# A change to a kernel

A Trainium2 kernel in raw Bass. Each change is traced through the code before it is run; then its result is given, and at the end why.

## The inputs

From the reference program:

~~~python
D_MODEL = 1024
BATCH = 1
SEQ = 512
DEPTH = 2
BLOCK = 128
EPS = 1e-6
HEAD_DIM = 64
SB_HEADS = 8
SW_HEADS = 8
SW_KV_HEADS = 2
SW_GROUP = SW_HEADS // SW_KV_HEADS
WINDOW = 128
SB_WIDTH = SB_HEADS * HEAD_DIM
SW_Q_WIDTH = SW_HEADS * HEAD_DIM
SW_KV_WIDTH = SW_KV_HEADS * HEAD_DIM
EVEN_SPLITS = [SB_WIDTH, SB_WIDTH, SB_WIDTH, SW_Q_WIDTH, SW_KV_WIDTH, SW_KV_WIDTH]
EVEN_IN_WIDTH = sum(EVEN_SPLITS)
EVEN_OUT_WIDTH = SB_WIDTH + SW_Q_WIDTH
REL_BUCKETS = 32
REL_MAX_DIST = 128
MLA_HEADS = 16
MLA_NOPE_DIM = 64
MLA_ROPE_DIM = 32
MLA_V_DIM = 64
MLA_Q_RANK = 384
MLA_KV_RANK = 256
MLA_DOWN_WIDTH = MLA_Q_RANK + MLA_KV_RANK + MLA_ROPE_DIM
ROPE_THETA = 10000.0
FFN_HIDDEN = -(-8 * D_MODEL // (3 * 256)) * 256
N_EVEN = (DEPTH + 1) // 2
N_ODD = DEPTH // 2
F32 = jnp.float32
DEPTH_2 = 1
MIX_DIM = D_MODEL
RWKV_HEADS = 8
RWKV_HEAD_DIM = 64
RWKV_DIM = RWKV_HEADS * RWKV_HEAD_DIM
LORA_W = 64
LORA_A = 64
LORA_G = 128
DIFF_HEADS = 4
DIFF_HEAD_DIM = 64
Q_BLOCK = 128
def setup_inputs(seed=0):
    out = dict(first_inputs(seed))
    for name, value in second_inputs(seed + 1).items():
        if name != "x":
            out[name + "_2"] = value
    return out
def setup_inputs(seed=0):
    import zlib
    import numpy as np
    out = dict(_drawn_inputs(seed))
    spreads = {}
    factors = {'even_sinks': 2.958,
     'mla_q_norm': 8.0,
     'mla_kv_norm': 7.014,
     'k_k_2': 8.0,
     'ln_x_b_2': 5.959,
     'lambda_q1_2': 4.301,
     'lambda_k1_2': 4.157,
     'lambda_q2_2': 5.789,
     'conv_b_2': 3.486}
    for name, (base, spread) in spreads.items():
        noise = np.random.default_rng([zlib.crc32(name.encode()), seed]).standard_normal(out[name].shape)
        drawn = base * np.exp(spread * noise) if base else spread * noise
        out[name] = __import__('jax').numpy.asarray(drawn.astype(out[name].dtype))
    for name, factor in factors.items():
        out[name] = (out[name] * factor).astype(out[name].dtype)
    return out
~~~

## The kernel

This version passes the check below. Parts that the changes do not touch are left out, as marked.

~~~python
from contextlib import ExitStack
import math
import numpy as np
import concourse.bass as bass
from concourse import mybir
F32 = mybir.dt.float32
F32R = mybir.dt.float32r
BF16 = mybir.dt.bfloat16
I32 = mybir.dt.int32
ACT = mybir.ActivationFunctionType
ALU = mybir.AluOpType
AX = mybir.AxisListType
P = 128
SEQ = 512
D = 1024
KT = D // P
ST = SEQ // P
# ... lines 18 to 37 left out
        at = sum(c.shape[1] for c in cols)
# ... lines 39 to 82 left out
VECTORS = [("attn_norm", 16), ("ffn_norm", 16), ("final_norm", 8), ("ln_attn_pre_2", 8), ("ln_attn_post_2", 8),
# ... lines 84 to 87 left out
def units_of(stages, d):
    units = []
    def rows(w, k0, kt, n0, n):
        return w[k0 * P:(k0 + kt) * P, n0:n0 + n].rearrange("(t p) n -> p t n", p=P)
    def linear(stage, w, total, width=256, kt=KT):
        for n0 in range(0, total, width):
            units.append((stage, rows(w, 0, kt, n0, min(width, total - n0))))
    def ffn(stage, gate, up, down):
        for n0 in range(0, HID, 256):
            units.append((stage + "_up", rows(gate, 0, KT, n0, 256)))
            units.append((stage + "_up", rows(up, 0, KT, n0, 256)))
        for k0 in range(0, HT, 2):
            units.append((stage + "_down", rows(down, k0, 2, 0, D)))
    for s in stages:
        if s == "even":
            w = d["even_w_in"][0]
            linear("even_qkv", w[:, 0:1536], 1536)
            for k0 in (0, 4):
                units.append(("even_qb", rows(w, k0, 4, 1536, 512)))
            units.append(("even_kvb", rows(w, 0, KT, 2048, 256)))
# ... lines 108 to 111 left out
        if s == "mla":
            w = d["mla_w_down"][0]
            for n0, n in ((0, 256), (256, 256), (512, 160)):
                units.append(("mla_down", rows(w, 0, KT, n0, n)))
            for half in range(2):
                linear(f"mla_q{half}", d["mla_w_uq"][0][:, 768 * half:768 * (half + 1)], 768, 384, 3)
                units.append((f"mla_kv{half}", rows(d["mla_w_ukv"][0], 0, 2, 1024 * half, 1024)))
# ... lines 119 to 127 left out
    for n, (name, _) in enumerate(units):
# ... lines 129 to 135 left out
SQUARES = {"even": ST, "pre": 16}
LIN_TILES = {"even": 8 + 8 + 4 + 1 + 1 + 8, "mla": 6 + 2 * (8 + 4 + 4) + 8, "mix2": 8 + 8 + 14 + 8}
def build(nc, d, out, scratch, stages):
# ... lines 139 to 142 left out
    for n, (name, tiles) in enumerate(NORMS):
# ... lines 144 to 154 left out
    hid_base = {s: HT * i for i, s in enumerate(ffn_order)}
    with ExitStack() as ctx:
        def sb(name, shape, dt=F32):
            return ctx.enter_context(nc.sbuf_tensor(name, shape, dt))
        def sem(name):
            return ctx.enter_context(nc.semaphore(name))
        bank = [ctx.enter_context(nc.psum_tensor(f"bank{i}", [P, 512], F32)) for i in range(8)]
        nconst = d["const_cols"].shape[1]
        con = sb("con", [P, nconst])
        X = sb("X", [P, KT, SEQ])
# ... lines 165 to 172 left out
        identB = sb("identB", [P, P], BF16)
        masks = sb("masks", [P, 2, P], BF16)
        vec = sb("vec", [P, 3 * P])
        small = sb("small", [P, 200])
        ARENA = 101 * 256
        with nc.sbuf_tensor("under_arena", [P, ARENA], F32R) as under_arena:
            pass
        arena = sb("arena", [P, ARENA])
# ... lines 181 to 185 left out
        def region(n, *shape):
            a = arena[:, taken[0]:taken[0] + n]
            taken[0] += n
            assert taken[0] <= ARENA, taken[0] * 4
            if len(shape) == 2:
                return a.rearrange("p (a b) -> p a b", b=shape[1])
            if len(shape) == 3:
                return a.rearrange("p (a b c) -> p a b c", b=shape[1], c=shape[2])
            if len(shape) == 4:
                return a.rearrange("p (a b c e) -> p a b c e", b=shape[1], c=shape[2], e=shape[3])
            return a
# ... lines 197 to 212 left out
        turned = sem("turned")
# ... lines 214 to 219 left out
        winbias_ready = sem("winbias_ready")
# ... lines 221 to 225 left out
        sq_used = sem("sq_used")
# ... lines 227 to 244 left out
        lin_free = sem("lin_free")
# ... lines 246 to 270 left out
        at_t = sem("at_t")
        at_pt = sem("at_pt")
        at_o = sem("at_o")
        at_on = sem("at_on")
        ot_ready = sem("ot_ready")
        ot_turned = sem("ot_turned")
        ot_hi = sem("ot_hi")
        ot_lo = sem("ot_lo")
# ... lines 279 to 285 stand in the diff
        sb_ohi = sem("sb_ohi")
        sb_olo = sem("sb_olo")
        pos_loaded = sem("pos_loaded")
        rope_arg = sem("rope_arg")
        rope_ready = sem("rope_ready")
        alibi_loaded = sem("alibi_loaded")
        lam_prod = sem("lam_prod")
# ... lines 293 to 351 left out
        rstd = region(512)
        squares = arena[:, 0:1536].rearrange("p (a b) -> p a b", b=512)
        sq_acc = arena[:, 1536:2048]
        base0 = taken[0]
        taken[0] = base0
        xtok = region(4096, ST, D)
        vrow = region(3 * P, 3, P)
        taken[0] = base0
        Pb = region(3 * 512, 3, 512)
        PTb = region(2 * 512, 2, 512)
# ... lines 362 to 369 stand in the diff
        vb = region(ST * P, ST, P)
        otok_e = region(ST * 512, ST, 512)
        winbias = region(8 * 256, 8, 256)
        sb_at = taken[0]
        Sb = region(2 * 512, 2, 512)
        region(2048)
        SBL = [region(1280) for _ in range(3)] + [otok_e.rearrange("p a b -> p (a b)")[:, 0:1280]]
# ... lines 377 to 384 stand in the diff
        taken[0] = base0
        hid = region(HT * SEQ, HT, SEQ)
        sg = region(2 * 512, 2, 512)
        cv = region(4 * 512, 4, 512)
        gp, ut = cv[:, 0:2, :], cv[:, 2:4, :]
        fin_at = taken[0]
        Y2 = region(KT * SEQ, KT, SEQ)
# ... lines 392 to 394 left out
        gain_row = arena[:, fin_at:fin_at + D]
        fin = arena[:, fin_at + D:fin_at + D + ST * D].rearrange("p (a n) -> p a n", n=D)
# ... lines 397 to 400 left out
        vm = region(ST * 512, ST, 512)
        latent_at = taken[0]
        region(ST * D)
        PTm = arena[:, latent_at:latent_at + 4 * 512].rearrange("p (a b) -> p a b", b=512)
# ... lines 405 to 425 left out
        odt = rstd.rearrange("p (a b) -> p a b", b=P)
        KRr, KRk = rr, sgw
        KRrk = arena[:, base1:base1 + 8 * SEQ].rearrange("p (a t s) -> p a t s", a=2, t=4)
# ... lines 429 to 432 left out
        taken[0] = base0
# ... lines 434 to 452 left out
        S = region(512, 2, 4, CH)
        XTbd = [x.rearrange("p (a b) -> p a b", b=P) for x in (under_split[:, 4096:6144], late_xt)]
        Pn, U = (NS[:, i, 0:4 * CH].rearrange("p (a b) -> p a b", b=CH) for i in range(2))
        taken[0] = base0
# ... lines 457 to 459 left out
        taken[0] = base0
# ... lines 461 to 506 left out
        for half in range(2):
            ATT[f"mla{half}"] = dict(g0=24 * half, list=[(2 * p + e, i, tiles) for p in range(4)
                                                         for i, tiles in enumerate(causal_groups()) for e in range(2)])
# ... lines 510 to 512 left out
        ATT["diff"].update(g0=48, h0=0, list=[(h, i, tiles) for h in range(8)
                                              for i, tiles in enumerate(ATT["diff"]["groups"])])
# ... lines 515 to 544 left out
        down_base = {s: KT * i for i, s in enumerate(ffn_order)}
# ... lines 546 to 549 left out
        def x_ready(name, p):
            return {"even": (turned_out, 1 + p + 1), "ffn0": (lin_free, out_tiles("even") + p + 1),
                    "mla": (down_added, down_base["ffn0"] + p + 1), "ffn1": (lin_free, out_tiles("mla") + p + 1),
                    "pre": (down_added, down_base["ffn1"] + p + 1), "post": (lin_free, out_tiles("mix2") + p + 1),
# ... lines 554 to 575 left out
        def units_read():
# ... lines 577 to 579 left out
            for u, (stage, _) in enumerate(units):
# ... lines 581 to 606 left out
            slot = 5 + pp if pp < 3 else pp - 4
            return XH[:, slot, :], XL[:, slot, :]
        LATENT_OUT = (4, 5, 6, 7, 3, 0, 1, 2)
        SCORE = (0, 1, 2, 7)
        def banded_keys(n):
            pair, i = divmod(n, 4)
            tiles = min(i + 1, 2)
# ... lines 614 to 619 stand in the diff
        def by_key_head(x, tiles):
            return x[:, 0:2 * P * tiles].rearrange("p (k s) -> p k s", k=2)
        def chunk(n):
            return slice(n * CH, (n + 1) * CH)
        def base_of(h):
            return 64 * (h % 2)
        def side(h):
            return slice(CH * h, CH * (h + 1))
        def quarter(q):
            return slice(BL * q, BL * (q + 1))
        def pairs(x):
            return x.rearrange("p (a b) -> p a b", a=4)
        def compact(b, at=0):
# ... lines 633 to 648 left out
        SBANK = {0: (0, 0), 1: (1, 0), 3: (1, 384), 2: (2, 0)}
        SBSET = ((4, 5, 6), (0, 1, 2))
# ... lines 651 to 655 left out
        def _(sp):
# ... lines 657 to 692 left out
            def half_unit(half):
                rows = slice(KT // 2 * half, KT // 2 * (half + 1))
                return w_raw[:, 0, 1024 * half:1024 * (half + 1)].rearrange("p (t n) -> p t n", n=256), units[0][1][:, rows, :]
# ... lines 696 to 705 left out
            while u < NU:
                stage = units[u][0]
                if stage.endswith("_up"):
# ... lines 709 to 711 left out
                    with sp.Fori(1, HT // 2) as i:
                        for c, w in enumerate((gate, up)):
# ... lines 714 to 735 left out
            for t in range(ST):
                rows = slice(P * t, P * (t + 1))
                for n in range(2):
                    if t == ST - 1 and n == 1:
# ... lines 740 to 742 left out
                    cols = slice(512 * n, 512 * (n + 1))
                    sp.dma_start(out[0][rows, cols], fin[:, t, cols]).then_inc(stored, 16)
            sp.wait_ge(stored, 16 * 2 * ST)
        @block.gpsimd
        def _(pool):
            links = [0]
            def link(ins):
                links[0] += 1
                ins.then_inc(pool_link, 1)
                pool.wait_ge(pool_link, links[0])
            def sum_squares(name):
                for k in range(tiles_of[name] - (name == "post")):
                    j = sq_base[name] + k
                    pool.wait_ge(sq_ready, j + 1)
                    if k == 0:
                        if norm_use[name]:
                            pool.wait_ge(ss_ready, norm_use[name])
                            pool.wait_ge(sq_used, summed(j))
                        pool.tensor_copy(sq_acc, squares[:, j % 3, :]).then_inc(sq_used, 1)
                    else:
                        pool.wait_ge(sq_used, summed(j))
# ... lines 764 to 776 stand in the diff
            for h in range(8):
                src = bass.AP(scratch.tensor, scratch.offset + 384 * h, [[1, P], [1, 256]])
                pool.dma_start(winrev[:, h, :], src).then_inc(bias_moved, 16)
            for n in range(16):
                lo = 256 - P * banded_keys(n)[2]
                weights = Pw[:, n % 4, :, lo:256]
                pool.wait_ge(wn_r, n + 1)
                pool.tensor_tensor(weights, weights, wrinv[:, n % 4, :].unsqueeze(2).broadcast_to([P, 2, 256 - lo]),
                                   ALU.mult).then_inc(wn_w, 1)
            for s in stages:
# ... lines 787 to 793 left out
                if s == "ffn2":
# ... lines 795 to 799 left out
                    for t in range(ST):
                        for n in range(2 if t < ST - 1 else 1):
# ... lines 802 to 808 left out
                if s == "mix2":
# ... lines 810 to 833 left out
                    for s in range(BL - 1):
# ... lines 835 to 840 left out
                        last = pool.tensor_tensor(to, to, fresh, ALU.subtract)
                        if s < BL - 2:
                            link(last)
                    last.then_inc(inv_solved, 1)
# ... lines 845 to 865 left out
                    def inner_rows(first, last):
                        for h in range(2):
                            m = pool.tensor_copy(Aq[quarter(2 * h), 4 * first:4 * last, :],
                                                 Ak[quarter(2 * h), 4 * first:4 * last, quarter(1)])
# ... lines 870 to 883 left out
        def _(act):
            links = [0]
            def link(ins):
                links[0] += 1
                ins.then_inc(act_link, 1)
                act.wait_ge(act_link, links[0])
            def exp_and_log():
                act.preload_act_table_set("natural_log_exp_and_others")
            def split(u):
# ... lines 893 to 897 left out
                for to, frm in split_pieces(u, w_raw, w_hi):
                    last = act.activation(to, frm, ACT.Copy)
                last.then_inc(w_hi_ready, 1)
            def square(j, src, scale):
                if j >= 3:
                    act.wait_ge(sq_used, summed(j - 2))
# ... lines 904 to 925 left out
            def turned_kept(k):
                act.wait_ge(turned, 10 + k + 1)
# ... lines 928 to 933 left out
            def reciprocal_root(name, to=rstd, eps=epsb[:, 0:1]):
# ... lines 935 to 937 left out
            def attention(name, between=lambda n: None):
# ... lines 939 to 948 left out
                for n, (h, gi, tiles) in enumerate(groups):
# ... lines 950 to 956 left out
                    for i, k0, nk, c in tiles:
                        last = act.activation(Pb[:, g % 3, c:c + P * nk], src[:, c:c + P * nk], ACT.Exp,
# ... lines 959 to 961 left out
                    last.then_inc(at_p, 1)
# ... lines 963 to 966 left out
            def latent_attention(half):
# ... lines 968 to 981 left out
                for n, (h, gi, tiles) in enumerate(groups):
# ... lines 983 to 987 left out
                    for i, k0, nk, c in tiles:
                        last = act.activation(Pm[:, g % 4, c:c + P * nk], src[:, c:c + P * nk], ACT.Exp,
                                              bias=negm[:, h % 2, i:i + 1], scale=qs[:, i:i + 1],
                                              accum_out=rsum[:, h % 2, i:i + 1])
                    last.then_inc(at_p, 1)
# ... lines 993 to 999 left out
            def banded_attention():
# ... lines 1001 to 1007 left out
                for n in range(16):
# ... lines 1009 to 1012 left out
                    for k in range(2):
                        last = act.activation(Pw[:, n % 4, k, lo:257], Sw[:, n % 2, k, lo:257], ACT.Exp, scale=-1.0,
                                              bias=wneg[:, n % 4, k:k + 1], accum_out=wsum[:, n % 4, k:k + 1])
                    last.then_inc(wn_p, 1)
# ... lines 1017 to 1030 left out
            def ln_part(h, piece):
                act.wait_ge(sb_z, 2 * h + piece + 1)
# ... lines 1033 to 1035 left out
                for b, lo, n in SBPIECE[piece]:
                    last = act.activation(SBL[h % 4][:, lo:lo + n], bank[SBSET[h % 2][b]][:, 0:n], ACT.Abs)
# ... lines 1038 to 1040 left out
            def stick_breaking():
                def weights(h, piece):
                    act.wait_ge(sb_sum, 2 * h + piece + 1)
                    for b, lo, n in SBPIECE[piece]:
                        last = act.activation(SBL[h % 4][:, lo:lo + n], bank[SBSET[h % 2][b]][:, 0:n], ACT.Exp)
                    last.then_inc(sb_w, 1)
# ... lines 1047 to 1197 left out
            def mla():
# ... lines 1199 to 1204 left out
                for k in range(3):
                    act.wait_ge(lin_free, L + k + 1)
                    square(sq_base["q"] + k, cq[:, k, :], 384.0 ** -0.5)
                split(down[2] + 1)
                for k in range(2):
                    act.wait_ge(lin_free, L + 3 + k + 1)
# ... lines 1211 to 1216 left out
                for half in range(2):
                    for u in tok_units(f"mla_q{half}"):
                        split(u + 1)
                        for t in range(4):
# ... lines 1221 to 1223 left out
                            if half == 0 and h == 0:
                                act.wait_ge(lin_free, L)
# ... lines 1226 to 1244 left out
            def mix2():
# ... lines 1246 to 1258 left out
                for u in rw:
                    if u > rw[1]:
                        split(u + 1)
                    for t in range(2):
                        j = 2 * (u - rw[0]) + t
                        act.wait_ge(lin_free, L + j + 1)
# ... lines 1265 to 1381 left out
        def _(dve):
            links = [0]
            def link(ins):
                links[0] += 1
                ins.then_inc(dve_link, 1)
                dve.wait_ge(dve_link, links[0])
            def split(u):
# ... lines 1389 to 1391 left out
                for (to, frm), (hi, _) in zip(split_pieces(u, w_raw, w_lo), split_pieces(u, w_raw, w_hi)):
                    last = dve.tensor_tensor(to, frm, hi.bitcast(F32), ALU.subtract)
                last.then_inc(w_lo_ready, 1)
# ... lines 1395 to 1402 left out
            def attention(name, between=lambda n: None):
# ... lines 1404 to 1406 left out
                def maxima(n):
# ... lines 1408 to 1415 left out
                    for i, k0, nk, c in tiles:
                        last = dve.tensor_reduce(rowmax[:, hh % 2, i:i + 1], src[:, c:c + P * nk], AX.X, ALU.max)
                    link(last)
# ... lines 1419 to 1442 left out
                def square_sum(h):
                    last = dve.tensor_reduce(ssd[:, 4 * (h // 2):4 * (h // 2) + 4], odt, AX.X, ALU.add)
                    if h == 7:
                        last.then_inc(sub_sum, 1)
                    else:
                        link(last)
                for n, (h, gi, tiles) in enumerate(groups):
# ... lines 1450 to 1493 left out
            def softplus(h, piece):
                dve.wait_ge(sb_ln, 2 * h + piece + 1)
                for b, lo, n in SBPIECE[piece]:
                    last = dve.scalar_tensor_tensor(SBL[h % 4][:, lo:lo + n], bank[SBSET[h % 2][b]][:, 0:n], 0.0,
                                                    SBL[h % 4][:, lo:lo + n], ALU.max, ALU.add)
                link(last)
            def two_parts(h, piece):
                if h >= 2:
                    dve.wait_ge(sb_sum, 2 * h - 3 + piece)
                lo, n = ((512, 768), (0, 512))[piece]
                at, to = sp_high[h % 2] + lo, sp_low[h % 2][1 - piece]
# ... lines 1505 to 1511 left out
            def stick_breaking():
                for h in range(2, 8):
                    for piece in range(2):
                        softplus(h, piece)
                        two_parts(h, piece)
# ... lines 1517 to 1519 left out
            def even():
                for f in range(KT):
                    dve.wait_ge(turned, f + 2)
# ... lines 1523 to 1535 left out
                for u in tok_units("even_qkv"):
                    split(u + 1)
                    j = u - first["even_qkv"]
                    if j == 0:
                        for t in range(ST):
                            dve.wait_ge(sq_ready, t + 1)
                            dve.tensor_scalar(sq_acc[:, P * t:P * (t + 1)], ident, xsq[:, t:t + 1], None, ALU.mult)\
                                .then_inc(sq_used, 1)
# ... lines 1544 to 1546 left out
                    if j >= 4:
                        for w in (2 * j - 8, 2 * j - 7):
                            dve.wait_ge(bias_turned, w + 2)
                            dve.tensor_scalar(winbias[:, 2 * w:2 * w + 2, :],
                                              bank[(4, 7)[w % 2]][:, :].rearrange("p (a b) -> p a b", b=256), -1.0, None,
                                              ALU.mult)\
                                .then_inc(winbias_ready, 1)
                    for t in range(2 if j < 4 else 4):
# ... lines 1555 to 1569 stand in the diff
                        L += 1
                    if j == 0:
                        dve.wait_ge(consts_loaded, 16)
                        dve.tensor_copy(identB[:, :], ident)
                        dve.tensor_copy(neg[:, 0, :], C("neg_suffix"))
                        dve.tensor_copy(neg[:, 1, :], C("neg_ones"))
                        dve.tensor_copy(masks[:, 0, :], C("mask_qk"))
                        dve.tensor_copy(masks[:, 1, :], C("mask_kq")).then_inc(setup_ready, 1)
# ... lines 1578 to 1599 left out
                for t in range(4):
                    dve.wait_ge(lin_ready, L + 1)
                    dve.tensor_tensor(qTb[:, t, :], bank[L % 4][:, :], rstd, ALU.mult).then_inc(lin_free, 1)
# ... lines 1603 to 1606 left out
                dve.tensor_tensor(kTb[0:64, 0, :], b[0:64, :], rstd[0:64, :], ALU.mult)
                dve.tensor_tensor(kTb[64:128, 1, :], b[64:128, :], rstd[64:128, :], ALU.mult).then_inc(lin_free, 1)
# ... lines 1609 to 1613 left out
                dve.tensor_tensor(flat, bank[KVB[1]][:, :], rstd, ALU.mult).then_inc(lin_free, 1)
# ... lines 1615 to 1617 left out
                dve.wait_ge(turned, 10)
# ... lines 1619 to 1622 left out
            def first_low(half):
                cols = slice(1024 * half, 1024 * (half + 1))
                m = dve.tensor_tensor(w_lo[:, 0, cols], w_raw[:, 0, cols], w_hi[:, 0, cols].bitcast(F32), ALU.subtract)
                m.then_inc(w_lo_ready if half else first_lo, 1)
            def residual(stage, L, name):
                for u in tok_units(stage):
                    split(u + 1)
                    for t in range(2):
# ... lines 1631 to 1637 left out
                        dve.tensor_tensor(X[:, n, :], X[:, n, :], bank[(L + n) % 4][:, :], ALU.add).then_inc(lin_free, 1)
# ... lines 1639 to 1648 left out
            def ffn(s):
# ... lines 1650 to 1662 left out
                def body(i):
                    for c in range(2):
                        dve.wait_ge(g_ready, i * 2 + (h0 + c + 1))
                        if s != "ffn2":
                            if not (isinstance(i, int) and i == 0 and h0 == 0):
                                dve.wait_ge(silu_done, i * 2 + h0)
                            dve.tensor_tensor(gp[:, c, :], bank[4 + c][:, :], rstd, ALU.mult).then_inc(g_out, 1)
                        else:
                            if not (isinstance(i, int) and i == 0):
                                dve.wait_ge(cv_act, i * 4)
                            dve.tensor_tensor(raw_u[:, c, :], bank[4 + c][:, :], rstd, ALU.mult).then_inc(g_out, 1)
# ... lines 1674 to 1680 left out
                    for c in range(2):
                        dve.wait_ge(u_ready, i * 2 + (h0 + c + 1))
                        to = ut if s != "ffn2" else raw_u[:, 2:4, :]
                        dve.tensor_tensor(to[:, c, :], bank[2 + c][:, :], rstd, ALU.mult).then_inc(u_out, 1)
# ... lines 1685 to 1747 left out
            def add_normed():
                dve.wait_ge(rstd_ready, norm_use["post"] + 1)
                dve.wait_ge(first_normed, KT)
                for k in range(KT):
                    dve.scalar_tensor_tensor(Y2[:, k, :], Y2[:, k, :], gain_of("post", k), rstd,
# ... lines 1753 to 1760 left out
            def sum_square(k):
# ... lines 1762 to 1765 left out
                if k == 1:
                    dve.wait_ge(ss_ready, norm_use["fpre"])
                    dve.tensor_tensor(sq_acc, squares[:, (j - 1) % 3, :], squares[:, j % 3, :], ALU.add).then_inc(sq_used, 2)
                else:
                    dve.wait_ge(sq_used, summed(j))
                    dve.tensor_tensor(sq_acc, sq_acc, squares[:, j % 3, :], ALU.add).then_inc(sq_used, 1)
            def last_norm():
                dve.wait_ge(side_loaded, 64)
                for t in range(ST):
# ... lines 1775 to 1778 left out
                    for n in range(2):
                        cols = slice(512 * n, 512 * (n + 1))
                        dve.scalar_tensor_tensor(fin[:, t, cols], bank[2 * t + n][:, :], frstd[:, t:t + 1],
                                                 gain_row[:, cols], ALU.mult, ALU.mult).then_inc(scaled_out, 1)
                o = feature_blocks(fin[:, ST - 1, 512:D])
                dve.wait_ge(scaled_out, KT + 2 * ST)
                dve.tensor_tensor(o, o, token_major(1, ST - 1), ALU.add).then_inc(normed_out, 1)
# ... lines 1786 to 1816 left out
            def latent_attention(half):
                A = ATT[f"mla{half}"]
                groups, g0 = A["list"], A["g0"]
                def maxima(n):
# ... lines 1821 to 1824 left out
                    for i, k0, nk, c in tiles:
                        last = dve.tensor_reduce(rowmax[:, h % 2, i:i + 1], bank[SCORE[g % 4]][:, c:c + P * nk], AX.X, ALU.max)
# ... lines 1827 to 1829 left out
                def normalised(n):
# ... lines 1831 to 1835 left out
                    for i, k0, nk, c in tiles:
                        w = Pm[:, g % 4, c:c + P * nk]
                        last = dve.tensor_scalar(w, w, rsum[:, h % 2, i:i + 1], None, ALU.mult)
                    last.then_inc(at_w, 1)
# ... lines 1840 to 1852 left out
            def mla():
                L = lin_base["mla"]
                for u in tok_units("mla_down"):
# ... lines 1856 to 1859 left out
                    for t in range(2):
                        b = bank[L % 4]
                        if i < 2 or t == 0:
                            dve.wait_ge(lin_ready, L + 1)
                            dve.tensor_tensor(cq[:, 2 * i + t, :], b[:, :], rstd, ALU.mult).then_inc(lin_free, 1)
                        else:
# ... lines 1866 to 1875 left out
                            dve.tensor_tensor(rtmp[64:96, 0, :], b[96:128, :], turn[32:64, :],
                                              ALU.mult).then_inc(lin_free, 1)
                            dve.wait_ge(lin_free, L + 1)
# ... lines 1879 to 1883 left out
                for half in range(2):
                    for u in tok_units(f"mla_q{half}"):
                        split(u + 1)
                        for t in range(4):
# ... lines 1888 to 1890 left out
                            dve.tensor_tensor(qc[64:128, h, :], bank[L % 4][64:128, :], rotab[64:128, :],
                                              ALU.mult).then_inc(lin_free, 1)
# ... lines 1893 to 1903 left out
                    for u in tok_units(f"mla_kv{half}"):
                        split(u + 1)
                        for t in range(4):
                            dve.wait_ge(lin_ready, L + 1)
                            dve.wait_ge(lin_act, 12 * half + 8 + t + 1)
                            dve.tensor_copy(kc[0:64, 2 * t + 1, :], bank[L % 4][64:128, :]).then_inc(lin_free, 1)
# ... lines 1910 to 1914 left out
                        for t in range(4):
                            dve.wait_ge(lin_ready, L + 1)
                            dve.tensor_copy(vm[:, t, :], bank[L % 4][:, :]).then_inc(lin_free, 1)
# ... lines 1918 to 1920 left out
            def mix2():
# ... lines 1922 to 1925 left out
                for u in tok_units("rwkv_in"):
# ... lines 1927 to 1929 left out
                    if i == 0:
                        second_squares()
                        dve.wait_ge(sq_used, all_summed("pre"))
# ... lines 1933 to 1941 left out
                    for t in range(2):
# ... lines 1943 to 1946 left out
                        dve.tensor_tensor(shift[:, j % 3, :], bank[L % 4][:, :], rstd, ALU.mult).then_inc(lin_free, 1)
# ... lines 1948 to 1957 left out
                def query_key(j):
# ... lines 1959 to 1963 left out
                    dve.tensor_tensor(to[0:64, 2 * h + 1, :], b[64:128, :], rstd[64:128, :], ALU.mult)\
                        .then_inc(lin_free, 1)
                def value(j):
                    at = 256 * (j // 4)
                    dve.wait_ge(lin_ready, L + 8 + j + 1)
                    dve.tensor_scalar(vd[j % 4][:, at:at + 256], bank[(L + 8 + j) % 4][:, 0:256], rcol[:, j % 4:j % 4 + 1],
                                      None, ALU.mult).then_inc(lin_free, 1)
# ... lines 1971 to 2007 left out
                for u in tok_units("mix_out"):
                    split(u + 1)
                    for t in range(2):
                        n = 2 * (u - first["mix_out"]) + t
                        dve.wait_ge(lin_ready, L + 1)
                        dve.tensor_copy(Y2[:, n, :], bank[L % 4][:, :]).then_inc(lin_free, 1)
# ... lines 2014 to 2019 left out
            def second_squares():
                for k in range(KT):
                    j = sq_base["pre"] + KT + k
                    dve.wait_ge(sq_ready, j + 1)
                    dve.wait_ge(sq_used, summed(j))
                    if k == 0:
                        dve.tensor_copy(sq_acc2, squares[:, j % 3, :]).then_inc(sq_used, 1)
                    else:
                        dve.tensor_tensor(sq_acc2, sq_acc2, squares[:, j % 3, :], ALU.add).then_inc(sq_used, 1)
# ... lines 2029 to 2139 left out
            dve.wait_ge(turned, 1)
# ... lines 2141 to 2145 left out
        def _(pe):
            def mean_squares(name):
                if norm_use[name]:
                    pe.wait_ge(rstd_ready, norm_use[name])
                pe.wait_ge(sq_used, all_summed(name))
                pe.matmul(bank[7][:, :], C("ones"), sq_acc, start=True, stop=True).then_inc(ss_ready, 1)
            def columns(name, src=rstd):
                pe.wait_ge(rstd_ready, norm_use[name] + 1)
                for s in range(ST):
                    m = pe.transpose(bank[5][:, P * s:P * (s + 1)], src[:, P * s:P * (s + 1)], ident)
                m.then_inc(rcol_turned, 1)
            def feature_tile(u, kt, n, cols, M, x0, L, first_k=True, last_k=True, release=False, to=None):
                hi, lo = wv(u, n, kt)
                to = L % 4 if to is None else to
                for k in range(kt):
                    for j, (w, x) in enumerate(((hi, XH), (hi, XL), (lo, XH))):
# ... lines 2162 to 2166 left out
            def feature_pair(u, n, cols, L, name):
                hi, lo = wv(u, n, KT)
                for p in range(KT):
                    k = tile_at(name, p)
                    pe.wait_ge(norm_lo, split_base[name] + p + 1)
                    for t in range(2):
                        for j, (w, x) in enumerate(((hi, XH), (hi, XL), (lo, XH))):
# ... lines 2174 to 2177 left out
            def token_tile(u, kt, n, cols, N, x0, s, L, to=None):
                hi, lo = wv(u, n, kt)
                to = L % 4 if to is None else to
                for k in range(kt):
                    for j, (w, x) in enumerate(((hi, XH), (hi, XL), (lo, XH))):
# ... lines 2183 to 2185 left out
            def late_unit(u, cols, L):
                hi, lo = wv(u, 256, KT)
                for k in range(KT):
                    for j, x in enumerate((XH, XL)):
# ... lines 2190 to 2194 left out
            def free(L):
                if L >= 4:
                    pe.wait_ge(lin_free, L - 3)
# ... lines 2198 to 2201 left out
            def linear(stage, L, release=False, late=None, skip=0):
                for u in tok_units(stage)[skip:]:
                    unit(u)
                    for t in range(2):
                        free(L)
                        if late and u == first[stage] and t == 0:
                            hi, lo = wv(u, 256, KT)
                            rows, name = late[1], late[0]
                            pe.wait_ge(ot_lo, ot_base[name] + min(rows.values()) - 1)
                            for p, k in enumerate([k for k in range(KT) if k not in rows] + list(rows)):
                                if k in rows:
                                    pe.wait_ge(ot_lo, ot_base[name] + rows[k])
                                for j, (w, x) in enumerate(((hi, XH), (hi, XL), (lo, XH))):
# ... lines 2215 to 2224 left out
            def attention(name, between=lambda n: None):
# ... lines 2226 to 2228 left out
                def scores(n):
# ... lines 2230 to 2233 left out
                    for i, k0, nk, c in tiles:
                        m = pe.matmul(bank[g % 3][:, c:c + P * nk], q(h)[:, P * i:P * (i + 1)],
                                      k(h)[:, P * k0:P * (k0 + nk)], start=True, stop=True)
                        if A["mask"]:
                            m = pe.matmul(bank[g % 3][:, c + P * (nk - 1):c + P * nk], identB[:, :], masks[:, 0, :],
                                          start=False, stop=True, skip_group_check=True)
                    m.then_inc(at_s, 1)
                def turn(n):
# ... lines 2242 to 2246 left out
                    for i, k0, nk, c in tiles:
                        for j in range(nk):
                            s = slice(c + P * j, c + P * (j + 1))
# ... lines 2250 to 2278 left out
            def latent_attention(half, L):
                A = ATT[f"mla{half}"]
                groups, g0 = A["list"], A["g0"]
                def scores(n):
# ... lines 2283 to 2286 left out
                    for i, k0, nk, c in tiles:
                        pe.matmul(bank[SCORE[g % 4]][:, c:c + P * nk], qc[:, h, P * i:P * (i + 1)],
                                  kc[:, h, P * k0:P * (k0 + nk)], start=True, stop=True)
                        m = pe.matmul(bank[SCORE[g % 4]][:, c + P * (nk - 1):c + P * nk], identB[:, :], masks[:, 0, :],
                                      start=False, stop=True, skip_group_check=True)
                    m.then_inc(at_s, 1)
                def turn(n):
# ... lines 2294 to 2298 left out
                    for i, k0, nk, c in tiles:
                        for j in range(nk):
                            s = slice(c + P * j, c + P * (j + 1))
# ... lines 2302 to 2320 left out
                pe.wait_ge(lin_free, L)
# ... lines 2322 to 2336 left out
            def banded_attention():
# ... lines 2338 to 2348 left out
                def values(n):
# ... lines 2350 to 2355 left out
                    for j in range(tiles):
                        for k in range(2):
                            h, c = banded_head(pair, k), P * (k * tiles + j)
                            m = pe.matmul(bank[(7, 3)[k]][side(h % 2), P * i:P * (i + 1)],
# ... lines 2360 to 2362 left out
                pe.wait_ge(sb_w, 16)
                banded_scores(3)
                for n in range(16):
                    if n + 4 < 16:
                        banded_scores(n + 4)
                    turn(n)
                    if 2 <= n < 10:
                        values(n - 2)
                    if n > 10:
                        values(n - 3)
# ... lines 2373 to 2388 stand in the diff
                    pe.wait_ge(sb_sp, 2 * h + piece + 1)
                    for j in keys:
                        bk, c = SBANK[j]
                        o = bank[SBSET[h % 2][bk]]
                        for e in range(3, j - 1, -1):
                            n, at = SEQ - P * e, SBOFF[e]
                            to = o[:, c + P * (e - j):c + SEQ - P * j]
                            low = sp_low[h % 2][0] if e == 0 else sp_low[h % 2][1] - 512 + at
                            for part in (sp_high[h % 2] + at, low):
                                m = pe.matmul(to, neg[:, 0 if e == j else 1, :], under_arena[:, part:part + n],
                                              start=False, stop=True, skip_group_check=True)
                    m.then_inc(sb_sum, 1)
            def values_turned(L):
                pe.wait_ge(lin_free, L)
                for t in range(ST):
                    m = pe.transpose(bank[KVB[0]][:, P * t:P * (t + 1)], vb[:, t, :], ident)
                m.then_inc(turned, 1)
            def stick_breaking(L):
                def values(t):
                    pe.wait_ge(sb_w, 4 * t + 4)
# ... lines 2409 to 2412 left out
                    for j in range(4):
                        for e in range(2):
                            h = 2 * t + e
                            m = pe.matmul(bank[SBOUT[t % 2]][side(e), P * j:SEQ], va[:, j, 64 * h:64 * h + 64],
# ... lines 2417 to 2420 left out
                for h in range(1, 8):
                    if h == 7:
                        pe.wait_ge(sb_w, 14)
# ... lines 2424 to 2431 left out
            def even():
                L = lin_base["even"]
                def turn(f):
# ... lines 2435 to 2437 left out
                    for i in range(ST):
                        m = pe.transpose(bank[4 + f % 4][:, P * i:P * (i + 1)], xtok[:, i, P * f:P * (f + 1)], ident)
                    m.then_inc(turned, 1)
# ... lines 2441 to 2505 left out
                for part, u in enumerate(tok_units("even_qb")):
# ... lines 2507 to 2516 left out
                pe.wait_ge(lin_free, L)
# ... lines 2518 to 2528 left out
            def ffn(s):
                name = s if s != "ffn2" else "fpre"
                u0, h0 = first[s + "_up"], hid_base[s]
                def first_pair():
                    pe.wait_ge(w_lo_ready, u0 + 1)
                    hi, lo = wv(u0, 256, KT)
                    for k in range(KT):
                        pe.wait_ge(norm_lo, split_base[name] + k + 1)
                        for c in range(2):
                            for j, (w, x) in enumerate(((hi, XH), (hi, XL), (lo, XH))):
# ... lines 2539 to 2543 left out
                def turn_kept(k):
# ... lines 2545 to 2551 left out
                    for i in range(ST):
                        m = pe.transpose(bank[TURN_BANK[k]][:, P * i:P * (i + 1)], X[:, k, P * i:P * (i + 1)], ident)
                    m.then_inc(turned, 1)
                def first_four():
# ... lines 2556 to 2559 left out
                    for k in range(KT):
# ... lines 2561 to 2563 left out
                        for part, (hi, lo) in enumerate(parts):
                            if part == 1 and k == KT - 1:
                                mean_squares(name)
                            for c in range(2):
                                for j, (w, x) in enumerate(((hi, XH), (hi, XL), (lo, XH))):
# ... lines 2569 to 2574 left out
                def pair(i, part):
                    pe.wait_ge(w_lo_ready, i * 2 + (u0 + part + 1))
                    for c in range(2):
                        b = (4, 2)[part] + c
                        if c == 0:
# ... lines 2580 to 2583 left out
                            else:
                                pe.wait_ge(lin_free, out_tiles({"ffn0": "even", "ffn1": "mla"}[s]) + KT)
                        hi, lo = wv(u0 + part, 256, KT)
                        for k in range(KT):
                            for j, (w, x) in enumerate(((hi, XH), (hi, XL), (lo, XH))):
# ... lines 2589 to 2609 left out
                def down_unit(slot, stop, ready):
# ... lines 2611 to 2615 left out
                    for c, p in steps:
                        for j, (w, a) in enumerate(((hi, XH), (hi, XL), (lo, XH))):
# ... lines 2618 to 2671 left out
            def mla():
# ... lines 2673 to 2690 left out
                for half in range(2):
# ... lines 2692 to 2716 left out
                    pe.wait_ge(lin_free, L - 1)
                    pe.wait_ge(lin_free, lin_base["mla"] + 6 + 16 * half + 8)
# ... lines 2719 to 2721 left out
            def mix2():
# ... lines 2723 to 2767 left out
                pe.wait_ge(lin_free, L)
# ... lines 2769 to 2774 left out
                pe.wait_ge(sq_used, all_summed("post"))
# ... lines 2776 to 2945 left out
            def group_norm(L):
# ... lines 2947 to 2959 left out
                def rows(k, start=False, stop=False):
# ... lines 2961 to 2989 left out
            m.then_inc(turned, 1)
# ... lines 2991 to 2997 left out
def kernel(**inputs):
# ... lines 2999 to 3002 left out
    rows = [np.asarray(inputs[n]).reshape(-1, P) for n, _ in VECTORS]
# ... lines 3004 to 3016 left out
~~~

## The check

Each version is built for the chip and then run in the instruction-level simulator with its race detector on. The run must end, and the outputs must be finite and agree with the reference within bounds. A version can fail by a data race, a semaphore race, a deadlock, NaN or inf, wrong values, a read of memory that it has not written, or a refusal by the build. The simulator fills memory that was never written with NaN and refuses most reads of bytes that still belong to an earlier tile.

## Change 1, to the kernel above

~~~diff
--- before.py
+++ after.py
@@ -279,7 +279,6 @@
         sb_z = sem("sb_z")
         sb_ln = sem("sb_ln")
         sb_sp = sem("sb_sp")
-        keys_zeroed = sem("keys_zeroed")
         sb_sum = sem("sb_sum")
         sb_w = sem("sb_w")
         sb_o = sem("sb_o")
@@ -362,8 +361,7 @@
         Pm = arena[:, base0:base0 + 4 * 512].rearrange("p (a b) -> p a b", b=512)
         base1 = taken[0]
         rstd1 = Pb[:, 1, :]
-        qTa = region(4 * SEQ, 4, SEQ)
-        kTa = region(4 * SEQ, 4, SEQ)
+        q2 = region(8 * SEQ, 8, SEQ)
         va = region(ST * 512, ST, 512)
         qTb = region(4 * SEQ, 4, SEQ)
         kTb = region(2 * SEQ, 2, SEQ)
@@ -377,8 +375,8 @@
         Pw = arena[:, base0:base0 + 4 * 516].rearrange("p (a k s) -> p a k s", a=4, k=2)
         Sw = arena[:, sb_at:sb_at + 2 * 516].rearrange("p (a k s) -> p a k s", a=2, k=2)
         PTw = arena[:, sb_at + 3072:sb_at + 3072 + 4 * 512].rearrange("p (a b) -> p a b", b=512)
-        key_tiles = [kTa[:, h, :] for h in range(4)] + [arena[:, base0 + 512 * h:base0 + 512 * (h + 1)] for h in range(4)]
-        key_blocks = (kTa, arena[:, base0:base0 + 2048].rearrange("p (a b) -> p a b", b=SEQ))
+        k2 = arena[:, base0:base0 + 2048].rearrange("p (h a b) -> p h a b", a=2, b=P)
+        KEYS_AT = {0: (0, 0), 3: (0, 1), 1: (1, 0), 2: (1, 1)}
         neg = under_arena[:, base0 + 2048:base0 + 2048 + 2 * P].rearrange("p (a b) -> p a b", b=P)
         sp_high = (sb_at, 0)
         sp_low = ((sb_at + 1280, sb_at + 1280 + 512), (sb_at + 2560, 1280))
@@ -614,6 +612,8 @@
             return pair, i, tiles, slice(P * (i + 1 - tiles), P * (i + 1))
         def banded_head(pair, k):
             return pair if k == 0 else 4 + (pair ^ 1)
+        def by_part(x):
+            return x.rearrange("p (a b) -> p a b", b=P)
         def two_heads(x, pair):
             first_head, other = banded_head(pair, 0), banded_head(pair, 1)
             return x[:, first_head:other + 1:other - first_head]
@@ -764,13 +764,6 @@
                         pool.tensor_tensor(sq_acc, sq_acc, squares[:, j % 3, :], ALU.add).then_inc(sq_used, 1)
             pool.dma_start(sinks, d["even_sinks"].broadcast_to([P, 8])).then_inc(side_loaded, 16)
             pool.dma_start(tabx[0:32, :], d["rel_bias_table"]).then_inc(side_loaded, 16)
-            pool.wait_ge(turned, 9)
-            pool.wait_ge(sq_used, ST)
-            for parity in range(2):
-                rows = slice(64 - 64 * parity, 128 - 64 * parity)
-                link(pool.memset(key_blocks[0][rows, parity:4:2, :], 0.0))
-                pool.memset(key_blocks[1][rows, parity:4:2, :], 0.0).then_inc(keys_zeroed, 1)
-                pool.wait_ge(keys_zeroed, parity + 1)
             pool.wait_ge(bias_row_ready, 1)
             pool.dma_start(scratch, brow[0:8, 0:384]).then_inc(bias_moved, 16)
             pool.wait_ge(bias_moved, 16)
@@ -1555,15 +1548,18 @@
                         dve.wait_ge(lin_ready, L + 1)
                         b = bank[L % 4]
                         if j < 2:
-                            dve.scalar_tensor_tensor(qTa[:, 2 * j + t, :], b[:, :], 0.125, rstd, ALU.mult, ALU.mult)\
-                                .then_inc(lin_free, 1)
+                            for h in range(2):
+                                for half in range(2):
+                                    last = dve.scalar_tensor_tensor(q2[side(half), 2 * (2 * j + t) + h, :], b[side(h), :], 0.125,
+                                                                    rstd[side(h), :], ALU.mult, ALU.mult)
+                            last.then_inc(lin_free, 1)
                         elif j < 4:
-                            if j == 2 and t == 0:
-                                dve.wait_ge(keys_zeroed, 2)
-                            h = 4 * (j - 2) + 2 * t
-                            dve.tensor_tensor(key_tiles[h][0:64, :], b[0:64, :], rstd[0:64, :], ALU.mult)
-                            dve.tensor_tensor(key_tiles[h + 1][64:128, :], b[64:128, :], rstd[64:128, :], ALU.mult)\
-                                .then_inc(lin_free, 1)
+                            for h in range(2):
+                                for half, blocks in enumerate((slice(0, 4, 3), slice(1, 3))):
+                                    last = dve.tensor_tensor(k2[side(half), 2 * (2 * j - 4 + t) + h, :, :],
+                                                             by_part(b)[side(h), blocks, :], by_part(rstd)[side(h), blocks, :],
+                                                             ALU.mult)
+                            last.then_inc(lin_free, 1)
                         else:
                             dve.tensor_scalar(va[:, t, 256 * (j - 4):256 * (j - 3)], b[:, 0:256], rcol[:, t:t + 1], None,
                                               ALU.mult).then_inc(lin_free, 1)
@@ -2373,16 +2369,18 @@
                 for n in range(13, 16):
                     values(n)
             def z(h):
+                def out(j, n):
+                    bk, c = SBANK[j]
+                    return bank[SBSET[h % 2][bk]][:, c:c + n]
+                for j in (1, 0, 2, 3):
+                    if h >= 2 and j < 2:
+                        pe.wait_ge(sb_w, 2 * h - 2 - j)
+                    half, a = KEYS_AT[j]
+                    pe.matmul(out(j, SEQ - P * j), k2[side(half), h, a, :], q2[side(half), h, P * j:SEQ],
+                              start=(j != 3), stop=True, skip_group_check=True)
                 for piece, keys in enumerate(((1, 3, 2), (0,))):
-                    if h >= 2:
-                        pe.wait_ge(sb_w, 2 * h - 3 + piece)
                     for j in keys:
-                        bk, c = SBANK[j]
-                        o = bank[SBSET[h % 2][bk]]
-                        pe.matmul(o[:, c:c + SEQ - P * j], key_tiles[h][:, P * j:P * (j + 1)], qTa[:, h // 2, P * j:SEQ],
-                                  start=(j != 3), stop=True, skip_group_check=True)
-                        m = pe.matmul(o[:, c:c + P], identB[:, :], masks[:, 1, :], start=False, stop=True,
-                                      skip_group_check=True)
+                        m = pe.matmul(out(j, P), identB[:, :], masks[:, 1, :], start=False, stop=True, skip_group_check=True)
                     m.then_inc(sb_z, 1)
             def suffix(h):
                 for piece, keys in enumerate(((3, 2, 1), (0,))):
~~~

### Trace

1. The diff, in order.
   - The semaphore `keys_zeroed` goes.
   - `qTa` and `kTa` (4·SEQ each) become `q2`, 8·SEQ, at the same start `base1`.
   - `key_tiles` and `key_blocks` become `k2`, 2048 columns at `base0`, with the map `KEYS_AT`.
   - A helper `by_part` is added.
   - The Pool memsets go, with the waits `turned` 9, `sq_used` ST and the `keys_zeroed` ones.
   - The DVE evacuation for j < 4 now issues four 64-partition instructions per tile, with one `lin_free` increment.
   - PE `z(h)` runs K=64 matmuls in the order 1, 0, 2, 3, then the four mask matmuls.

2. Layout. `Pb` and `PTb` take 1536 + 1024, so `base1` = `base0` + 2560. The old pair covered base0+2560..6656, and `q2` covers the same, so `va`, `sb_at` and the later regions do not move. `k2` has 8 heads × 2 slots × 128 = 2048 columns and ends where `neg` starts. The space total is unchanged.

3. Does `q2` or `k2` land on live bytes? `xtok` is base0..base0+4096 and `vrow` ends at +4480. Its readers are PE transposes and, for the even norm, presumably ACT squares. Pool used to be the engine that waited for `turned` 9 and `sq_used` ST. DVE is now the only writer. In `even()` it runs `dve.wait_ge(turned, f + 2)` for f = 0..7, reaching 9. At j = 0 it runs `dve.wait_ge(sq_ready, t + 1)` up to 4, before any write to `q2`. Both waits precede every new write, so the removed Pool waits are replaced on DVE by those lines.

4. What else did the removed Pool waits guard? After them Pool waits for `bias_row_ready` and moves `brow` to `scratch`, then fills `winrev`. The lines that place `brow` and `winrev` are left out, and none of the printed regions of this stage names them. For the `sq_used` count, Pool's next increment comes in `sum_squares`. That waits `ss_ready` at `norm_use[name]`, which PE raises only after `all_summed` of the earlier norm. The increments stay ordered. `link` counts itself, so dropping two links moves no constant.

5. The query evacuation. At j=0, t=0, h=0, half=0 it writes `q2[0:64, 0]` from `b[0:64]`; half=1 writes `q2[64:128, 0]` from the same rows. h=1 reads `b[64:128]` for head 1. At j=1, t=1 the index is 2·3 + h = 6, 7. `region(512, 2, 4, CH)` gives CH = 64, so `side` is a half. Eight heads × two halves cover all of `q2`. One input is PSUM and one is SBUF, so the Trainium skill's limit of one PSUM tensor input holds, and its hang with two SBUF inputs in different quadrants cannot arise. Moving rows 64:128 to 0:64 already occurs in `to[0:64, 2 * h + 1, :]`.

6. The key evacuation. At j=2, t=0 the heads are 0 and 1; at j=3, t=1 they are 6 and 7. Half 0 takes `slice(0, 4, 3)`, blocks 0 and 3, into slots 0 and 1. Half 1 takes `slice(1, 3)`, blocks 1 and 2. `KEYS_AT` says 0→(0,0), 3→(0,1), 1→(1,0), 2→(1,1), which matches. Shapes are [64,2,128] on all three operands. `by_part(b)` reshapes the bank directly, where other lines slice `[:, :]` first; a reshape of a tensor is a supported form. No half needs zeros now, because the contraction covers 64 rows only. Every byte `z` reads is written.

7. `lin_free` is raised on the last of four instructions. The DVE queue is strict FIFO, and the code already signals key pairs on the second of two, so the bank is released after all four reads.

8. `z` flags. Bank slot 1 holds j=1 at columns 0..383 and j=3 at 384..511. j=1 has `start=True` and clears the whole bank's bits. j=3 comes later without start, so it overwrites clear columns 384..511. Each mask then adds on 128 columns that are already written. j=0 and j=2 start their own banks. Values equal the old zero-padded products: the dropped rows contributed zero.

9. Do different row tiles collide in a bank? j=1 (rows 64..127) and j=3 (rows 0..63) both write slot 1. The Trainium skill warns that row tiles may not write one bank at the same time. Between them stand j=0 on rows 0..63 (512 columns) and j=2 on rows 64..127. j=2 reuses the rows of j=1, and matmuls start and end in program order, so j=3 starts only behind j=2. The adjacent pairs 1/0, 0/2 and 2/3 use different banks. The masks use all 128 rows. The spacing is what keeps them apart.

10. Semaphore waits in `z`. For h=2, j=1 waits `sb_w` 1 and j=0 waits 2. For h=7 they are 11 and 12. These are the old values, and j=2 and j=3 follow both. The difference is that the second wait now precedes the first `sb_z` increment. Can that close a cycle? `sb_w` 2h−2 is `weights(h-2, 1)`, which needs `sb_sum` from `suffix(h-2)`. It would deadlock if ACT queued `ln_part(h, 0)` ahead of `weights(h-2, 1)`, since that waits `sb_z` 2h+1. The ACT loop that sets this order is left out, as is the PE loop body, so no cycle can be shown. This stays the open risk.

11. Signals to ACT. `sb_z` for piece 0 follows masks 1, 3, 2 and for piece 1 follows mask 0, which writes another bank set slot. In-order matmul completion makes both cover the K=64 products.

12. Later reuse of `k2` by `Pw`: the old heads 4..7 sat in the same columns and were read through z(7), so the last reader is unchanged. `q2` heads 4..7 in the former `kTa` bytes live until z(7), and no printed region of this stage aliases them.

13. Weighing. Layout, coverage, ordering and flags close on printed lines. The riskiest new access is the DVE write of `q2` and `k2` over `xtok`, closed by `dve.wait_ge(turned, f + 2)` and `dve.wait_ge(sq_ready, t + 1)`. The earlier wait on `sb_w` in `z` is the likeliest way to fail, as a hang, but rests on an unseen ACT order. The forecast is a pass with that reservation.

Verdict before the run: it passes the check (chance of passing: 68 in 100).

### Result

The version failed with a data race.

~~~text
PsumBankConflict: PSUM bank conflict (core 0): PE WRITE(bank5) and the earlier PE WRITE(bank5) both use PSUM bank 5, partitions 0-31, and nothing orders them: the earlier instruction is PE instruction #438 and engine PE is only synchronized with PE instructions through #341. PSUM collision: two Tensor Engine matmuls from different row tiles (stationary operands at SBUF partitions 64 and 0, tiling mode 64x128) write the same PSUM bank quadrant (partitions 0-127 and 0-127) without ordering. The PE array runs different row tiles of one tiling mode concurrently; on trn2 this is NRT error 1004 (PSUM_COLLISION) at 4 or more fp32 columns per matmul and silently wrong sums at 1-2 columns.
Prior Instruction I-6097 :  PE Matmult wait:S[winbias_ready]>=4 out=[dt.float32@bank5_set:[[512, 128], [1, 384]]] in=[dt.float32@arena_set+1660032:[[25856, 64], [1, 384]], dt.float32@arena_set+1657344:[[25856, 64], [1, 128]]] start_tensor_calc=True stop_tensor_calc=True tile_size=(64, 128) tile_position=(64, 0) 
Current Instruction I-6100 :  PE Matmult out=[dt.float32@bank5_set+384:[[512, 128], [1, 128]]] in=[dt.float32@arena_set+5504:[[25856, 64], [1, 128]], dt.float32@arena_set+2688:[[25856, 64], [1, 128]]] start_tensor_calc=False stop_tensor_calc=True tile_size=(64, 128) tile_position=(0, 0) 
~~~

## Trying a fix

Step 9 of the trace weighed this pair and wrongly cleared it. The prior write to bank5 is head 0's key block 1: its operands start 64 rows in (64 × 25856 = 1654784, plus 2560 and 5248), at tile position (64, 0). The current write is block 3, operands at 2688 and 5504, position (0, 0), into column 384 of that bank. `SBANK` puts both in slot 1, while `KEYS_AT` puts them in different halves. The two matmuls between them are not synchronisation: PE is synchronised with itself through #341 only, and the earlier write is #438. Every head repeats this. A repair must give all K=64 writers of a bank one row tile. Pairing blocks 1 and 3 in half 1, and 0 and 2 in half 0, does so without a wait; the evacuation slices must match.

~~~diff
--- before.py
+++ after.py
@@ -377,5 +377,5 @@
         PTw = arena[:, sb_at + 3072:sb_at + 3072 + 4 * 512].rearrange("p (a b) -> p a b", b=512)
         k2 = arena[:, base0:base0 + 2048].rearrange("p (h a b) -> p h a b", a=2, b=P)
-        KEYS_AT = {0: (0, 0), 3: (0, 1), 1: (1, 0), 2: (1, 1)}
+        KEYS_AT = {0: (0, 0), 2: (0, 1), 1: (1, 0), 3: (1, 1)}
         neg = under_arena[:, base0 + 2048:base0 + 2048 + 2 * P].rearrange("p (a b) -> p a b", b=P)
         sp_high = (sb_at, 0)
@@ -1556,5 +1556,5 @@
                         elif j < 4:
                             for h in range(2):
-                                for half, blocks in enumerate((slice(0, 4, 3), slice(1, 3))):
+                                for half, blocks in enumerate((slice(0, 4, 2), slice(1, 4, 2))):
                                     last = dve.tensor_tensor(k2[side(half), 2 * (2 * j - 4 + t) + h, :, :],
                                                              by_part(b)[side(h), blocks, :], by_part(rstd)[side(h), blocks, :],
~~~

Blocks 1 and 3 now share rows 64..127, and blocks 0 and 2, on rows 0..63, have banks of their own, in both sets of `SBSET`. The slices fill the slots that the new map names; shapes, counts, flags and space stay. Neighbouring matmuls in `z` still alternate halves but use different banks. The remaining risk is step 10's: for h >= 2 the second `sb_w` wait precedes the first `sb_z` increment, and the left-out ACT order could make that a deadlock. Chance of passing: 77 in 100.

The patched version passed the check.

The run confirms that one row tile per bank removes the collision, and that step 10's possible deadlock did not occur in the simulator; the patched version was not run on a chip. The patch cures the fault. The forecast's "still alternate halves" is false: the order 1, 0, 2, 3 now uses halves 1, 0, 0, 1. The order 1, 0, 3, 2 in `z` would restore alternation. The forecast's "must" is also too strong: an explicit wait for key 1's write before key 3's would order the two as well.

## Why change 1 failed

The rule is in the message and on the Trainium skill's PSUM page: different row tiles may not write one bank at once, disjoint columns do not help, and software must synchronise them. The matmuls of the original `z` read all 128 partitions, so `z` used no row tiles. The skill measured such collisions; whether these two overlap on a chip behind two intervening matmuls is not run.

The trace in hindsight. Step 9 cited the right rule, then closed it with "The spacing is what keeps them apart."

It took program order of starts and ends as ordering of PSUM writes between row tiles. Matmuls on different row tiles keep that order and still run concurrently, with starts about 4 ns apart. The wait in the key loop, `pe.wait_ge(sb_w, 2 * h - 2 - j)`, holds for `h >= 2` and `j < 2`, so in `z(0)` no wait lies between the two writes. For heads 2 to 7 the wait of key 0 lies between them, but it counts the weights of head h - 2, so it does not order key 1's write before key 3's. `SBANK`, `SBSET` and `KEYS_AT` give the bank and tiles before any run.

Step 13 then left step 9 out of its ranking and called the DVE writes riskiest. Its claim that ordering closes on printed lines is false for this pair. Step 10's possible hang is not the reported fault.

To carry over. When full-height matmuls are split into K=64 row tiles, list bank, start partition and tiling mode for every pair: two different row tiles of one tiling mode writing one 32-partition quadrant of one bank (here each matmul writes all four) need explicit synchronisation, the same row tile, or different banks. Matmuls issued between them are not counted as ordering by this checker.
